# A change to a kernel

A Trainium2 kernel in raw Bass. Each change is traced through the code before it is run; then its result is given, and at the end why.

## The inputs

From the reference program:

~~~python
D_MODEL = 1024
BATCH = 1
SEQ = 512
DEPTH = 1
N_HEADS = 8
HEAD_DIM = 64
ATTN_WIDTH = N_HEADS * HEAD_DIM
KV_LATENT = 128
IDX_HEADS = 4
IDX_DIM = 32
TOPK_MAX = 256
Q_BLOCK = 128
ATTN_SCALE = HEAD_DIM ** -0.5
IDX_W_SCALE = (IDX_HEADS ** -0.5) * (IDX_DIM ** -0.5)
POOL_WINDOWS = (2, 4, 8, 16)
POOL_GROUPS = 4
POOL_GROUP_DIM = 128
POOL_WIDTH = POOL_GROUPS * POOL_GROUP_DIM
N_EXPERTS = 32
TOP_K = 4
D_FF = D_MODEL // 2
MOE_BLOCK = 512
SWIGLU_LIMIT = 7.0
SWIGLU_ALPHA = 1.702
RMS_EPS = 1e-6
COL_WIDTHS = (ATTN_WIDTH, KV_LATENT, IDX_HEADS * IDX_DIM, IDX_DIM, IDX_HEADS, POOL_WIDTH, D_MODEL, D_MODEL)
IN_WIDTH = sum(COL_WIDTHS)
SPLIT_OFFSETS = tuple(int(v) for v in np.cumsum(COL_WIDTHS)[:-1])
kernel_name = 'hybrid_dsa_pool_moe_adaln'
_drawn_inputs = setup_inputs
def setup_inputs(seed: int = 0) -> dict:
    key = jax.random.key(seed)
    ks = jax.random.split(key, 24)
    f32 = jnp.float32
    nrm = lambda k, shp, s: jax.random.normal(k, shp, f32) * s
    D = D_MODEL
    return {
        'x': nrm(ks[0], (BATCH, SEQ, D), 1.0),
        'c': nrm(ks[1], (BATCH, D), 1.0),
        'norm1_g': 1.0 + nrm(ks[2], (DEPTH, D), 0.05),
        'norm2_g': 1.0 + nrm(ks[3], (DEPTH, D), 0.05),
        'w_ada': nrm(ks[4], (DEPTH, D, 6 * D), 0.5 * D ** -0.5),
        'b_ada': nrm(ks[5], (DEPTH, 6 * D), 0.02),
        'w_in': nrm(ks[6], (DEPTH, D, IN_WIDTH), D ** -0.5),
        'kv_norm_g': 1.0 + nrm(ks[7], (DEPTH, KV_LATENT), 0.05),
        'w_uk': nrm(ks[8], (DEPTH, KV_LATENT, N_HEADS, HEAD_DIM), HEAD_DIM ** -0.5),
        'w_uv': nrm(ks[9], (DEPTH, KV_LATENT, N_HEADS, HEAD_DIM), KV_LATENT ** -0.5),
        'w_pool': nrm(ks[10], (DEPTH, POOL_GROUPS, POOL_GROUP_DIM, POOL_GROUP_DIM), POOL_GROUP_DIM ** -0.5),
        'pool_scale': 1.0 + nrm(ks[11], (DEPTH, POOL_WIDTH), 0.1),
        'w_a_up': nrm(ks[12], (DEPTH, ATTN_WIDTH, D), ATTN_WIDTH ** -0.5),
        'w_b_up': nrm(ks[13], (DEPTH, POOL_WIDTH, D), POOL_WIDTH ** -0.5),
        'w_out': nrm(ks[14], (DEPTH, D, D), D ** -0.5),
        'w_router': nrm(ks[15], (DEPTH, D, N_EXPERTS), D ** -0.5),
        'b_router': nrm(ks[16], (DEPTH, N_EXPERTS), 0.01),
        'w_gu': nrm(ks[17], (DEPTH, N_EXPERTS, D, 2 * D_FF), D ** -0.5),
        'b_gu': nrm(ks[18], (DEPTH, N_EXPERTS, 2 * D_FF), 0.02),
        'w_down': nrm(ks[19], (DEPTH, N_EXPERTS, D_FF, D), D_FF ** -0.5),
        'b_down': nrm(ks[20], (DEPTH, N_EXPERTS, D), 0.02),
        'final_g': 1.0 + nrm(ks[21], (D,), 0.05),
    }
def setup_inputs(seed=0):
    import zlib
    import numpy as np
    out = dict(_drawn_inputs(seed))
    spreads = {}
    factors = {'norm1_g': 2.991,
     'kv_norm_g': 4.879,
     'b_router': 11.006,
     'b_gu': 8.0,
     'b_down': 23.288,
     'norm2_g': 2.769}
    for name, (base, spread) in spreads.items():
        noise = np.random.default_rng([zlib.crc32(name.encode()), seed]).standard_normal(out[name].shape)
        drawn = base * np.exp(spread * noise) if base else spread * noise
        out[name] = __import__('jax').numpy.asarray(drawn.astype(out[name].dtype))
    for name, factor in factors.items():
        out[name] = (out[name] * factor).astype(out[name].dtype)
    return out
~~~

## The kernel

This version passes the check below. Parts that the changes do not touch are left out, as marked.

~~~python
# ... lines 1 to 3 stand in the diff
from concourse.alu_op_type import AluOpType as ALU
F32 = mybir.dt.float32
BF16 = mybir.dt.bfloat16
F32R = mybir.dt.float32r
U32 = mybir.dt.uint32
ACT = mybir.ActivationFunctionType
AX = mybir.AxisListType
P = 128
T, D = 512, 1024
C = T // P
KD = D // P
H, HD = 8, 64
# ... lines 16 to 22 left out
NE, TOPK, DFF = 32, 4, 512
KF = DFF // P
LIMIT, ALPHA, EPS = 7.0, 1.702, 1e-6
# ... lines 26 to 35 left out
HIDDEN = -1e30
NOWHERE = 4096.0
# ... lines 38 to 46 stand in the diff
    ctx = ExitStack()
    with ctx:
        def sb(name, shape, dt=F32):
            return ctx.enter_context(nc.sbuf_tensor(name, shape, dt))
        def sem(name):
            return ctx.enter_context(nc.semaphore(name))
        h2_dram = nc.dram_tensor("h2_rows", (T, HX), F32).ap()
# ... lines 54 to 56 left out
        mix = sb("mix", [P, 4096])
# ... lines 58 to 80 left out
        wr = sb("wr", [P, KD, NE])
# ... lines 82 to 84 left out
        nm1 = sb("nm1", [P, C])
        mask = sb("mask", [P, C, NE])
# ... lines 87 to 93 stand in the diff
        cmax = sb("cmax", [P, 1])
# ... lines 95 to 99 left out
        ps = ctx.enter_context(nc.psum_tensor("ps", [P, 8, CH], F32))
# ... lines 101 to 104 left out
        parts.enter_context(nc.sbuf_tensor("parts_gap", [P, 4096], F32))
        h_lo = parts.enter_context(nc.sbuf_tensor("h_lo", [P, KD, T], F32R))
        parts.close()
        X = sb("X", [P, C, D])
        ring3 = sb("ring3", [P, 4096])
        ring = [ring012[:, 0, :], ring012[:, 1, :], ring012[:, 2, :], ring3[:, :]]
        early = ExitStack()
        hT = early.enter_context(nc.sbuf_tensor("hT", [P, KD, T], F32))
        area_b = early.enter_context(nc.sbuf_tensor("area_b", [P, 4096], F32))
# ... lines 114 to 121 stand in the diff
        qT = area_b[:, 2048:4096].rearrange("p (g t) -> p g t", g=PG)
        dT = qT
        h2 = area_a[:, :].rearrange("p (c d) -> p c d", c=C)
# ... lines 125 to 132 left out
        A2b = attn[:, 1024:2048]
        sh2b = attn[:, 2048:3072]
# ... lines 135 to 150 left out
        ss3, rstd3, ss4, rstd4 = (col[:, 32 + 4 * i:36 + 4 * i] for i in range(4))
# ... lines 152 to 155 left out
        OHE = 4
# ... lines 157 to 160 left out
        braw = T3[0:3 * NE, 0:2, :].rearrange("p a t -> p (a t)")
        bres = uvp[0:3 * NE, :, :].rearrange("p a t -> p (a t)")
# ... lines 163 to 169 stand in the diff
        actT = attn[:, 1536:1536 + KF * slots].rearrange("p (k s) -> p k s", k=KF)
# ... lines 171 to 194 left out
        before = [None if n < FR else max(m for m in range(n) if slot_of[m] == slot_of[n])
                  for n in range(len(PIECES))]
# ... lines 197 to 239 left out
        for ch in range(C):
# ... lines 241 to 251 left out
        piece_in = [sem(f"piece_in{i}") for i in range(4)]
# ... lines 253 to 263 left out
        uk_in, uv_in, pool_in, wr_in, bg_in = (sem("uk_in"), sem("uv_in"), sem("pool_in"),
                                               sem("wr_in"), sem("bg_in"))
        brow_in, row_out, rows_in, g2_in = sem("brow_in"), sem("row_out"), sem("rows_in"), sem("g2_in")
        h2_out, wt_out, zero_out = sem("h2_out"), sem("wt_out"), sem("zero_out")
# ... lines 268 to 276 left out
        ss3_ok, h2_ok = sem("ss3_ok"), sem("h2_ok")
        nm_ok, ex_ok, wt_ok = sem("nm_ok"), sem("ex_ok"), sem("wt_ok")
        iug_ok, ius_ok, wc_ok = sem("iug_ok"), sem("ius_ok"), sem("wc_ok")
        pool_steps, dve_steps = sem("pool_steps"), sem("dve_steps")
        up_ok, prod_ok = sem("up_ok"), sem("prod_ok")
        mask_ok, oh_ok, oh_used, idx_ok = sem("mask_ok"), sem("oh_ok"), sem("oh_used"), sem("idx_ok")
        b3_ok = sem("b3_ok")
# ... lines 284 to 294 stand in the diff
        ov_tx, ov_xt, ov_gu, ov_gt, ov_th, ov_av = (sem("ov_" + n) for n in
                                                    ("tx", "xt", "gu", "gt", "th", "av"))
        ov_ta, ov_at, ov_dn, ov_y, ov_add = (sem("ov_" + n) for n in ("ta", "at", "dn", "y", "add"))
        ov_rk, ov_i1, ov_up, ov_wc = (sem("ov_" + n) for n in ("rk", "i1", "up", "wc"))
# ... lines 299 to 303 left out
        def rows(dram):
            return dram.rearrange("(c p) d -> p c d", p=P)
# ... lines 306 to 320 stand in the diff
        BLOCKS = [(kind, m) for kind, count in (("q", 4), ("pool", PG), ("gb", KD), ("ga", KD)) for m in range(count)]
        block_no = {kb: n for n, kb in enumerate(BLOCKS)}
# ... lines 323 to 344 left out
        def turned(b):
            return ps[:, b, :].rearrange("p (k s) -> p k s", k=4)[:, :, 0:slots]
        block = ctx.enter_context(nc.Block())
        @block.sync
        def _(sp):
# ... lines 350 to 354 left out
            def used(n):
                kind, i, _ = PIECES[n]
                if kind == "a":
                    sp.wait_ge(acc_ok, i + 1)
                elif kind in ("wb", "wa"):
                    sp.wait_ge(u_lo_ok, KD if kind == "wb" else 2 * KD)
                elif kind in ("q", "pool", "gb", "ga"):
                    sp.wait_ge(b_lo_ok, block_no[LAST_JOB[kind, i]] + 1)
                else:
                    sp.wait_ge(job_done, number[LAST_JOB[kind, i]] + 1)
            for n, (kind, i, src) in enumerate(PIECES):
                if n >= FR:
                    used(before[n])
                sp.dma_start(piece(kind, i), src).then_inc(piece_in[slot_of[n]], 16)
# ... lines 369 to 400 stand in the diff
                load_rest(i * 2, 0)
# ... lines 402 to 404 left out
            sp.wait_ge(job_done, number["rout", C - 1] + 1)
            sp.dma_start(bdn, b_down[0].rearrange("e (a n) -> e a n", a=2)).then_inc(bd_in, 16)
            sp.dma_start(fgb, spread(final_g)).then_inc(fg_in, 16)
            most = sp.value_load(cmaxi[0:1, 0:1], min_val=0, max_val=T)
            with sp.If(most > slots):
# ... lines 410 to 417 stand in the diff
            for ch in range(C):
                sp.wait_ge(res_ok, ch + 1)
                sp.dma_start(rows(out[0])[:, ch, :], res[:, ch, :]).then_inc(out_done, 16)
            sp.wait_ge(out_done, 16 * C)
        @block.gpsimd
        def _(pool):
            chain = [0]
            def link(ins):
                chain[0] += 1
                ins.then_inc(pool_chain, 1)
                pool.wait_ge(pool_chain, chain[0])
# ... lines 429 to 465 left out
            for h in range(H):
                at = HD * (h % 2)
# ... lines 468 to 480 left out
            for g, w in enumerate(WINDOWS):
# ... lines 482 to 486 left out
                while span < w:
                    dst = win[:, n % 2, :]
# ... lines 489 to 494 left out
                nc.gpsimd.tensor_tensor(dT[:, g, :], dT[:, g, :], apad[:, g, PAD:PAD + T],
                                        ALU.subtract).then_inc(d_ok, 1)
# ... lines 497 to 504 left out
            pool.wait_ge(job_done, number["V", C - 1] + 1)
# ... lines 506 to 511 stand in the diff
            link(nc.gpsimd.tensor_copy(b3[2 * NE:3 * NE, :], bres[2 * NE:3 * NE, :]))
            link(nc.gpsimd.tensor_tensor(braw[2 * NE:3 * NE, :], bres[2 * NE:3 * NE, :],
                                         b3[2 * NE:3 * NE, :], ALU.subtract))
            nc.gpsimd.tensor_copy(b3[2 * NE:3 * NE, :], braw[2 * NE:3 * NE, :]).then_inc(b3_ok, 1)
# ... lines 516 to 521 left out
            pool.wait_ge(by_vec, emptied[number["row", 11]])
# ... lines 523 to 527 left out
            pool.dma_start(sh2b, spread(ada_dram[1])).then_inc(rows_in, 16)
            pool.dma_start(A2b, spread(ada_dram[2])).then_inc(rows_in, 16)
# ... lines 530 to 532 left out
            for ch in range(C):
                pool.wait_ge(h2_ok, ch + 1)
                pool.dma_start(rows(h2_dram)[:, ch, 0:D], h2[:, ch, :]).then_inc(h2_out, 16)
# ... lines 536 to 542 stand in the diff
                                        in_offset=bass.IndirectOffsetOnAxis(ap=iug[0:slots, b:b + 1], axis=0),
                                        bounds_check=last_row, oob_is_err=False).then_inc(done, 16)
            def scatter(b, which, done):
                pool.indirect_dma_start(out=y_dram, in_=Y[0:slots, b, :], in_offset=None,
                                        out_offset=bass.IndirectOffsetOnAxis(ap=which, axis=0),
                                        bounds_check=last_row, oob_is_err=False,
                                        compute_op=ALU.add).then_inc(done, 16)
            pool.wait_ge(h2_out, 16 * C)
            pool.wait_ge(wt_out, 16)
# ... lines 552 to 602 left out
        def _(act):
            chain = [0]
            def link(ins):
                chain[0] += 1
                ins.then_inc(act_chain, 1)
                act.wait_ge(act_chain, chain[0])
# ... lines 609 to 619 left out
            for ch in range(C):
                nc.scalar.activation(xn[:, ch, :], X[:, ch, :], ACT.Copy,
                                     scale=rstd[:, ch:ch + 1]).then_inc(xn_ok, 1)
# ... lines 623 to 688 left out
            for g in range(NGR):
# ... lines 690 to 709 left out
                if g == 0:
                    for i in range(PG):
                        nc.scalar.activation(zT[:, i, :], job("z", i), ACT.Copy,
                                             scale=svT[:, 24 + i:25 + i]).then_inc(by_act, 1)
# ... lines 714 to 725 left out
            for m in range(KD):
                src = job("ga", m)
                if m >= 2:
                    act.wait_ge(by_vec, emptied[number["A", m - 2]])
# ... lines 730 to 743 stand in the diff
                buffer_free(act, ("merged", k))
                nc.scalar.activation(merged_part(k, 0), mT[:, k, :], ACT.Copy)
                nc.scalar.activation(w_out_part(k, 0), piece("wo", 0)[:, k, :], ACT.Copy).then_inc(o_hi_ok, 1)
            def h2T_copy(ch):
                for half in range(2):
                    nc.scalar.activation(h2T[:, 4 * half:4 * half + 4, ch * P:(ch + 1) * P],
                                         job("h2T", 2 * ch + half).rearrange("p (k t) -> p k t", k=4),
                                         ACT.Copy).then_inc(by_act, 1)
            def logits(ch):
                act.wait_ge(wr_in, 32)
# ... lines 754 to 768 left out
            for ch in range(C):
# ... lines 770 to 776 stand in the diff
            def rows_high(e):
# ... lines 778 to 817 stand in the diff
                    with act.Fori(0, NE) as e:
# ... lines 819 to 826 stand in the diff
            act.wait_ge(ss_ok, 1)
# ... lines 828 to 834 left out
        def _(dve):
            chain = [0]
            def link(ins):
                chain[0] += 1
                ins.then_inc(dve_chain, 1)
                dve.wait_ge(dve_chain, chain[0])
# ... lines 841 to 931 left out
            def ada_rows(j):
                r, half = (j - 4) // 2, (j - 4) % 2
                row = small[32 * r:32 * r + 1, 1536 * half:1536 * half + CH]
                v.tensor_tensor(row, job("row", j)[32 * r:32 * r + 1, :], row, ALU.add).then_inc(by_vec, 1)
# ... lines 936 to 955 left out
            def up_low(kind, m):
                dve.wait_ge(u_hi_ok, (KD if kind == "A" else 0) + m + 1)
                at = buffer_of((kind, m))
# ... lines 959 to 1010 left out
            for m in range(KD):
# ... lines 1012 to 1021 left out
                v.tensor_tensor(mT[:, m, :], mT[:, m, :], t, ALU.add).then_inc(by_vec, 1)
                if m < KD - 2:
                    up_low("A", m + 1)
            for k in range(1, KD):
# ... lines 1026 to 1043 stand in the diff
                t = relu[:, ch % 2, :]
                link(v.scalar_tensor_tensor(out=t, in0=b_, scalar=0.5, in1=g1b[:, sl], op0=ALU.mult,
                                            op1=ALU.mult))
                v.tensor_tensor(X[:, ch, sl], X[:, ch, sl], t, ALU.add).then_inc(by_vec, 1)
# ... lines 1048 to 1061 left out
            v.tensor_scalar(nm1[:, :], m8[:, :, 0], -1.0, None, ALU.mult).then_inc(nm_ok, 1)
# ... lines 1063 to 1069 left out
            def token_softmax():
                dve.wait_ge(ex_ok, C)
                link(v.tensor_tensor(wts[:, :, :], ex[:, :, :], mask[:, :, :], ALU.mult))
                link(v.reduce_sum(sm[:, 0, :], wts[:, :, :], axis=AX.X))
# ... lines 1074 to 1081 stand in the diff
                                        scalar=1.0, in1=mask[:, :, :], op0=ALU.add, op1=ALU.mult))
            v.tensor_copy(cmaxi[:, :], cmax[:, :])
            v.tensor_scalar(rankm[:, :, :], rankm[:, :, :], -1.0, None, ALU.add).then_inc(by_vec, 1)
            dve.wait_ge(by_vec, emptied[number["rank", 0]])
            def rows_low(e):
                dve.wait_ge(xh_ok, e + 1)
                for half in range(2):
# ... lines 1089 to 1097 stand in the diff
                link(v.tensor_scalar(ixa[:, 1, lo:lo + n], b_[:, :, 0], float(P), None, ALU.mult))
                link(v.tensor_tensor(ixa[:, 1, lo:lo + n], b_[:, :, 1], ixa[:, 1, lo:lo + n], ALU.add))
                return v.tensor_tensor(idx[:, lo:lo + n], ixa[:, 0, lo:lo + n], ixa[:, 1, lo:lo + n], ALU.add)
            for g in range(NE // OHE):
# ... lines 1102 to 1110 left out
                if g == 1:
# ... lines 1112 to 1124 stand in the diff
                dve.wait_ge(dn_done, e + 1)
                dve.wait_ge(wc_ok, e + 1)
                if reused:
                    dve.wait_ge(y_added, e * 16 - 16)
                for half in range(2):
                    sl = slice(half * CH, (half + 1) * CH)
                    last = v.scalar_tensor_tensor(out=Y[0:slots, b, sl], in0=ps[0:slots, 2 + half, :],
# ... lines 1132 to 1170 stand in the diff
                with dve.Fori(0, OVER) as r:
                    v.tensor_scalar(rankm[:, :, :], rankm[:, :, :], -float(slots), None, ALU.add).then_inc(ov_rk, 1)
                    dve.wait_ge(ov_rk, r + 1)
                    dve.sem_inc(dve_steps, 1)
                    with dve.Fori(0, NE) as e:
# ... lines 1176 to 1184 left out
                        v.tensor_scalar(ixa[:, 1, 0:1], b_[:, 0:1], float(P), None, ALU.mult).then_inc(ov_i1, 1)
                        dve.wait_ge(ov_i1, n * 2 + 1)
# ... lines 1187 to 1203 stand in the diff
                            sl = slice(half * CH, (half + 1) * CH)
                            last = v.scalar_tensor_tensor(out=Y[0:slots, 0, sl], in0=ps[0:slots, 2 + half, :],
# ... lines 1206 to 1230 left out
        def _(pe):
            mm = nc.tensor.matmul
# ... lines 1233 to 1252 left out
            for i in range(8):
# ... lines 1254 to 1256 left out
                for k in range(4):
                    at = (4 * half + k) * P
# ... lines 1259 to 1361 left out
            def branch(kind, m):
# ... lines 1363 to 1365 left out
                at = buffer_of((kind, m))
# ... lines 1367 to 1378 left out
            def h2_turn(ch):
                pe.wait_ge(h2_ok, ch + 1)
                for half in range(2):
                    b_ = start("h2T", 2 * ch + half)
                    for k in range(4):
                        at = (4 * half + k) * P
# ... lines 1385 to 1427 left out
            def turn_rows(b, done):
# ... lines 1429 to 1431 left out
                last.then_inc(done, 1)
            def biases(e, half):
# ... lines 1434 to 1453 stand in the diff
                for e in range(g * OHE, (g + 1) * OHE):
                    b_ = bank("ix", min(g, 1))
                    at = 3 * (e if g == 0 else e - OHE)
# ... lines 1457 to 1465 left out
            pe.wait_ge(xg_in[0], 16)
# ... lines 1467 to 1476 stand in the diff
                for k in range(KF):
                    last = nc.tensor.transpose(ps[:, 6, k * P:k * P + slots], av[:, k * P:(k + 1) * P],
                                               ident[0:slots, 0:slots])
                last.then_inc(done, 1)
            def down(w, done):
                for half in range(2):
                    for k in range(KF):
# ... lines 1484 to 1504 stand in the diff
            expert(1, 1, 0)
# ... lines 1506 to 1509 left out
            pe.wait_ge(wt_ok, 1)
            for ch in range(C):
# ... lines 1512 to 1521 stand in the diff
                    with pe.Fori(0, NE) as e:
# ... lines 1523 to 1527 left out
                        pe.wait_ge(ov_xg, n * 16 + 16)
# ... lines 1529 to 1536 stand in the diff
                        down(down_w[0], ov_dn)
# ... lines 1538 to 1564 left out
~~~

## The check

Each version is built for the chip and then run in the instruction-level simulator with its race detector on. The run must end, and the outputs must be finite and agree with the reference within bounds. A version can fail by a data race, a semaphore race, a deadlock, NaN or inf, wrong values, a read of memory that it has not written, or a refusal by the build. The simulator fills memory that was never written with NaN and refuses most reads of bytes that still belong to an earlier tile.

## Change 1, to the kernel above

~~~diff
--- before.py
+++ after.py
@@ -1,3 +1,4 @@
+import math
 from contextlib import ExitStack
 import concourse.bass as bass
 from concourse import mybir
@@ -38,9 +39,11 @@
 SLOTS = 96
 HX = D + NE
 CH = 512
-GK = 2
-GP = KD // GK
+HK = KD // 2
+KFR = 2
 NG = 4
+SEQ = KD + KFR
+SIG_MAX = 1.0 / (1.0 + math.exp(-ALPHA * LIMIT))
 def trunk(nc, x, c, norm1_g, norm2_g, w_ada, b_ada, w_in, kv_norm_g, w_uk, w_uv, w_pool, pool_scale,
           w_a_up, w_b_up, w_out, w_router, b_router, w_gu, b_gu, w_down, b_down, final_g, out,
           slots=SLOTS):
@@ -87,7 +90,6 @@
         maskh = sb("maskh", [P, C, NE], BF16)
         sm = sb("sm", [P, 2, C])
         wts = sb("wts", [P, C, NE])
-        wth = sb("wth", [P, C, NE])
         rankm = sb("rankm", [P, C, NE])
         ixa = sb("ixa", [P, 2, NE])
         idx = sb("idx", [P, NE], U32)
@@ -114,8 +116,9 @@
         area_a = early.enter_context(nc.sbuf_tensor("area_a", [P, 4096], F32))
         early.close()
         late = sb("late", [P, 4, T])
-        xhl = sb("xhl", [P, 2, KD, P], F32R)[:, :, :, 0:slots]
-        whl = sb("whl", [P, NG, 2, GK, CH], F32R)
+        xhl = sb("xhl", [P, 2, KD, slots], F32R)
+        ahl = sb("ahl", [P, 2, KFR, slots], F32R)
+        whl = sb("whl", [P, NG, 2, D], F32R)
         q_latT = hT
         xn = area_a[:, :].rearrange("p (c d) -> p c d", c=C)
         zT = area_b[:, 0:2048].rearrange("p (g t) -> p g t", g=PG)
@@ -163,7 +166,6 @@
         XG = apad[:, :, :].rearrange("p g t -> p (g t)").rearrange("p (b d) -> p b d", b=2)
         xgT = mix[:, 0:KD * slots].rearrange("p (k s) -> p k s", k=KD)
         Y = mix[:, 1024:3072].rearrange("p (b d) -> p b d", b=2)
-        gt = mix[0:slots, 3072:3584]
         up1 = mix[0:slots, 3584:4096]
         th = attn[0:slots, 512:1024]
         av = attn[0:slots, 1024:1536]
@@ -284,11 +286,12 @@
         act_chain, dve_chain, pool_chain = sem("act_chain"), sem("dve_chain"), sem("pool_chain")
         xg_in = [sem("xg_in0"), sem("xg_in1")]
         tx_done = sem("tx_done")
-        gt_ok, th_ok, av_ok = sem("gt_ok"), sem("th_ok"), sem("av_ok")
+        th_ok, av_ok = sem("th_ok"), sem("av_ok")
         hi_ok, lo_ok = sem("hi_ok"), sem("lo_ok")
         granule_used = sem("granule_used")
         xh_ok, xl_ok = sem("xh_ok"), sem("xl_ok")
         ta_done, actT_ok, dn_done, y_ok = sem("ta_done"), sem("actT_ok"), sem("dn_done"), sem("y_ok")
+        ah_ok, al_ok = sem("ah_ok"), sem("al_ok")
         y_added = sem("y_added")
         ov_go, ov_w, ov_oh, ov_ix, ov_idx, ov_xg = (sem("ov_" + n) for n in
                                                     ("go", "w", "oh", "ix", "idx", "xg"))
@@ -306,15 +309,25 @@
         def spread(row, n=D):
             return row.rearrange("(o n) -> o n", o=1).broadcast_to([P, n])
         def expert_pieces(e):
-            gu = w_gu[0, bass.ds(e, 1), :, :].rearrange("a (k p) n -> p (a k) n", p=P)
-            dn = w_down[0, bass.ds(e, 1), :, :].rearrange("a (k p) n -> p (a k) n", p=P)
-            return gu[:, :, 0:DFF], gu[:, :, DFF:2 * DFF], dn
+            gu = w_gu[0, bass.ds(e, 1), :, :].rearrange("a (p k) n -> p (a k n)", k=KD)
+            dn = w_down[0, bass.ds(e, 1), :, :].rearrange("a (p k) n -> p (a k n)", k=KF)
+            return gu[:, 0:HK * D], gu[:, HK * D:KD * D], dn
         SG, SU, SD = FR - 1, slot_of[NFP - 3], (slot_of[NFP - 2], slot_of[NFP - 1])
-        gate_w, up_w = (ring[s].rearrange("p (k n) -> p k n", k=KD) for s in (SG, SU))
+        gu_w = [ring[s].rearrange("p (k n) -> p k n", k=HK) for s in (SG, SU)]
         down_w = [ring[s].rearrange("p (k n) -> p k n", k=KF) for s in SD]
         front_of = [slot_of.count(s) for s in range(FR)]
         def came(eng, slot, n):
             eng.wait_ge(piece_in[slot], n * 16 + 16 * (front_of[slot] + 1))
+        def up_at(e, i):
+            return i if isinstance(e, int) and e == 0 else e * SEQ - KFR + i
+        def down_at(e, i):
+            return e * SEQ + SEQ - KFR + KD + i
+        def buffer_at(parity, i, down=False):
+            return ((2 + parity) * SEQ + (SEQ - KFR + KD if down else -KFR) + i) % NG
+        def up_buffer(e, parity, i):
+            return i % NG if isinstance(e, int) and e == 0 else buffer_at(parity, i)
+        def gu_part(i):
+            return gu_w[i // HK][:, i % HK, :]
         def front_came(eng, kind, i=0):
             n = place[kind, i]
             eng.wait_ge(piece_in[slot_of[n]], 16 * (slot_of[:n + 1].count(slot_of[n])))
@@ -369,32 +382,32 @@
                 if n == 3:
                     sp.dma_start(kvgb[:, :], spread(kv_norm_g[0], LAT)).then_inc(kvg_in, 16)
                 if n == 5:
-                    sp.dma_start(wr[:, :, :], w_router[0].rearrange("(k p) n -> p k n", p=P)).then_inc(wr_in, 16)
+                    sp.dma_start(wr[:, :, :], w_router[0].rearrange("(p k) n -> p k n", k=KD)).then_inc(wr_in, 16)
                     sp.dma_start(br[:, :], b_router[0].rearrange("(e o) -> e o", o=1)).then_inc(wr_in, 16)
             sp.wait_ge(job_done, number["ga", KD - 1] + 1)
             for ch in range(C):
                 sp.dma_start(X[:, ch, :], rows(x[0])[:, ch, :]).then_inc(x_back[ch], 16)
             srcs = expert_pieces(0)
-            for j, slot, dst in ((1, SU, up_w), (0, SG, gate_w), (2, SD[0], down_w[0])):
+            for j, slot, dst in ((1, SU, ring[SU]), (0, SG, ring[SG]), (2, SD[0], ring[SD[0]])):
                 if j:
                     used(NFP - 4 + j)
                 else:
                     sp.wait_ge(job_done, number["out", 2 * C - 2] + 1)
                 sp.dma_start(dst, srcs[j]).then_inc(piece_in[slot], 16)
             def load_gate(e):
-                sp.wait_ge(lo_ok, e * 2 * GP - GP)
-                sp.dma_start(gate_w, expert_pieces(e)[0]).then_inc(piece_in[SG], 16)
+                sp.wait_ge(lo_ok, up_at(e - 1, HK))
+                sp.dma_start(ring[SG], expert_pieces(e)[0]).then_inc(piece_in[SG], 16)
             def load_rest(e, b, first=False, last=False):
                 if first:
                     used(NFP - 1)
-                    sp.dma_start(down_w[b], expert_pieces(e)[2]).then_inc(piece_in[SD[b]], 16)
-                sp.wait_ge(lo_ok, e * 2 * GP)
-                sp.dma_start(up_w, expert_pieces(e)[1]).then_inc(piece_in[SU], 16)
+                    sp.dma_start(ring[SD[b]], expert_pieces(e)[2]).then_inc(piece_in[SD[b]], 16)
+                sp.wait_ge(lo_ok, up_at(e - 1, KD))
+                sp.dma_start(ring[SU], expert_pieces(e)[1]).then_inc(piece_in[SU], 16)
                 if not last:
                     load_gate(e + 1)
                 if not first:
                     sp.wait_ge(dn_done, e - 1)
-                    sp.dma_start(down_w[b], expert_pieces(e)[2]).then_inc(piece_in[SD[b]], 16)
+                    sp.dma_start(ring[SD[b]], expert_pieces(e)[2]).then_inc(piece_in[SD[b]], 16)
             load_gate(1)
             load_rest(1, 1, first=True)
             with sp.Fori(1, NE // 2 - 1) as i:
@@ -410,8 +423,8 @@
                 with sp.Fori(0, OVER) as r:
                     with sp.Fori(0, NE) as e:
                         sp.wait_ge(ov_go, r * NE + e + 1)
-                        for d_, s_ in zip((gate_w, up_w, down_w[0]), expert_pieces(e)):
-                            sp.dma_start(d_, s_).then_inc(ov_w, 16)
+                        for slot, s_ in zip((SG, SU, SD[0]), expert_pieces(e)):
+                            sp.dma_start(ring[slot], s_).then_inc(ov_w, 16)
             sp.wait_ge(moe_done, 1)
             for ch in range(C):
                 sp.dma_start(Yin[:, ch, :], rows(y_dram)[:, ch, :]).then_inc(y_in[ch], 16)
@@ -506,6 +519,7 @@
             for part in range(3):
                 pool.dma_start(braw[part * NE:(part + 1) * NE, :], b_gu[0]).then_inc(bg_in, 16)
             pool.wait_ge(bg_in, 48)
+            link(nc.gpsimd.tensor_scalar(braw[:, DFF:2 * DFF], braw[:, DFF:2 * DFF], 1.0, 0.0, ALU.add, ALU.add))
             link(nc.gpsimd.tensor_copy(b3, braw))
             link(nc.gpsimd.tensor_tensor(bres, braw, b3, ALU.subtract))
             nc.gpsimd.tensor_copy(b3[NE:2 * NE, :], bres[NE:2 * NE, :])
@@ -536,7 +550,7 @@
             pool.wait_ge(ss3_ok, C)
             pool.dma_start(g2b, spread(ada_dram[3])).then_inc(g2_in, 16)
             pool.wait_ge(wt_ok, 1)
-            pool.dma_start(rows(h2_dram)[:, :, D:HX], wth[:, :, :]).then_inc(wt_out, 16)
+            pool.dma_start(rows(h2_dram)[:, :, D:HX], wts[:, :, :]).then_inc(wt_out, 16)
             last_row = pool.to_reg(T - 1)
             def gather(b, done):
                 pool.indirect_dma_start(out=XG[0:slots, b, :], out_offset=None, in_=h2_dram,
@@ -730,14 +744,19 @@
                 nc.scalar.activation(relu[:, m % 2, :], src, ACT.Tanh, scale=0.5).then_inc(by_act, 1)
                 up_high("A", m)
                 block_high(block_no["ga", m] + 2)
-            def weights_high(e, up, first=False):
-                came(act, SU if up else SG, e)
-                w = up_w if up else gate_w
-                for j in range(GP):
-                    if not first:
-                        act.wait_ge(granule_used, e * 2 * GP + (up * GP + j - NG + 1))
-                    nc.scalar.activation(whl[:, j % NG, 0, :, :], w[:, j * GK:(j + 1) * GK, :],
-                                         ACT.Copy).then_inc(hi_ok, 1)
+            def hi_part(n, buf, part):
+                if not isinstance(n, int) or n >= NG:
+                    act.wait_ge(granule_used, n - NG + 1)
+                nc.scalar.activation(whl[:, buf, 0, :], part, ACT.Copy).then_inc(hi_ok, 1)
+            def up_high_parts(e, parity, lo, hi):
+                for i in range(lo, hi):
+                    if i % HK == 0:
+                        came(act, SU if i else SG, e)
+                    hi_part(up_at(e, i), up_buffer(e, parity, i), gu_part(i))
+            def down_high_parts(e, parity, half_e):
+                came(act, SD[parity], half_e)
+                for i in range(KFR):
+                    hi_part(down_at(e, i), buffer_at(parity, i, down=True), down_w[parity][:, i, :])
             for k in range(KD):
                 front_came(act, "wo", 0)
                 act.wait_ge(by_vec, emptied[number["A", k]])
@@ -770,7 +789,7 @@
                 nc.scalar.activation(ex[:, ch, :], lg[:, ch, 0:NE], ACT.Exp, bias=nm1[:, ch:ch + 1]).then_inc(ex_ok, 1)
             act.wait_ge(h2_out, 16 * C)
             act.wait_ge(zero_out, 16 * 8)
-            weights_high(0, 0, first=True)
+            up_high_parts(0, 0, 0, HK)
             def xgT_copy(ok):
                 nc.scalar.activation(xgT[:, 0:4, :], turned(4), ACT.Copy)
                 nc.scalar.activation(xgT[:, 4:8, :], turned(5), ACT.Copy).then_inc(ok, 1)
@@ -778,40 +797,46 @@
                 act.wait_ge(tx_done, e + 1)
                 nc.scalar.activation(xhl[:, 0, 0:4, :], turned(4), ACT.Copy)
                 nc.scalar.activation(xhl[:, 0, 4:8, :], turned(5), ACT.Copy).then_inc(xh_ok, 1)
-            def tanh_gate(e):
-                act.wait_ge(gt_ok, e + 1)
-                nc.scalar.activation(th, gt, ACT.Tanh, scale=0.5 * ALPHA).then_inc(th_ok, 1)
+            def gate_sigmoid(e):
+                act.wait_ge(granule_used, up_at(e, KD))
+                nc.scalar.activation(th, ps[0:slots, 0, :], ACT.Sigmoid, scale=ALPHA).then_inc(th_ok, 1)
             def token_weights(e, b):
                 nc.scalar.activation(WC[0:slots, b:b + 1], XG[0:slots, b, bass.ds(e + D, 1)], ACT.Copy).then_inc(wc_ok, 1)
             def actT_copy(e):
                 act.wait_ge(ta_done, e + 1)
-                nc.scalar.activation(actT[:, :, :], turned(6), ACT.Copy).then_inc(actT_ok, 1)
-            def expert(e, b, last=False):
-                weights_high(e, 1)
-                tanh_gate(e)
+                nc.scalar.activation(actT[:, KFR:KF, :], turned(6)[:, KFR:KF, :], ACT.Copy).then_inc(actT_ok, 1)
+                nc.scalar.activation(ahl[:, 0, :, :], turned(6)[:, 0:KFR, :], ACT.Copy).then_inc(ah_ok, 1)
+            def expert(e, b, half_e, last=False):
+                up_high_parts(e, b, HK, KD)
+                down_high_parts(e - 1, 1 - b, half_e + b - 1)
                 if not last:
-                    weights_high(e + 1, 0)
+                    up_high_parts(e + 1, 1 - b, 0, 2)
+                gate_sigmoid(e)
+                if not last:
                     rows_high(e + 1)
+                    up_high_parts(e + 1, 1 - b, 2, HK)
                 actT_copy(e)
                 if not last:
                     act.wait_ge(y_ok, e)
                     token_weights(e + 1, 1 - b)
             rows_high(0)
             token_weights(0, 0)
-            weights_high(0, 1)
-            tanh_gate(0)
-            weights_high(1, 0)
+            up_high_parts(0, 0, HK, KD)
+            up_high_parts(1, 1, 0, 2)
+            gate_sigmoid(0)
             rows_high(1)
             token_weights(1, 1)
+            up_high_parts(1, 1, 2, HK)
             actT_copy(0)
-            expert(1, 1)
-            expert(2, 0)
+            expert(1, 1, 0)
+            expert(2, 0, 1)
             with act.Fori(1, NE // 2 - 1) as i:
-                expert(i * 2 + 1, 1)
-                expert(i * 2 + 2, 0)
+                expert(i * 2 + 1, 1, i)
+                expert(i * 2 + 2, 0, i + 1)
             act.wait_ge(wtT_done, 1)
             nc.scalar.activation(wtT, ps[0:NE, 7, :], ACT.Copy).then_inc(wtT_ok, 1)
-            expert(NE - 1, 1, last=True)
+            expert(NE - 1, 1, NE // 2 - 1, last=True)
+            down_high_parts(NE - 1, 1, NE // 2 - 1)
             most = act.value_load(cmaxi[0:1, 0:1], min_val=0, max_val=T)
             with act.If(most > slots):
                 with act.Fori(0, OVER) as r:
@@ -819,8 +844,8 @@
                         n = r * NE + e
                         act.wait_ge(ov_tx, n + 1)
                         xgT_copy(ov_xt)
-                        act.wait_ge(ov_gt, n + 1)
-                        nc.scalar.activation(th, gt, ACT.Tanh, scale=0.5 * ALPHA).then_inc(ov_th, 1)
+                        act.wait_ge(ov_gu, n * 2 + 1)
+                        nc.scalar.activation(th, ps[0:slots, 0, :], ACT.Sigmoid, scale=ALPHA).then_inc(ov_th, 1)
                         act.wait_ge(ov_ta, n + 1)
                         nc.scalar.activation(actT[:, :, :], turned(6), ACT.Copy).then_inc(ov_at, 1)
                         nc.scalar.activation(WC[0:slots, 0:1], XG[0:slots, 0, bass.ds(e + D, 1)], ACT.Copy).then_inc(ov_wc, 1)
@@ -1026,18 +1051,24 @@
                 merged_low(k)
             dve.wait_ge(rows_in, 64)
             link(v.scalar_tensor_tensor(out=A2b, in0=A2b, scalar=1.0, in1=n2b, op0=ALU.add, op1=ALU.mult))
-            def weights_low(e, up, granules=range(GP)):
-                w = up_w if up else gate_w
-                for j in granules:
-                    dve.wait_ge(hi_ok, e * 2 * GP + (up * GP + j + 1))
-                    v.tensor_tensor(whl[:, j % NG, 1, :, :], w[:, j * GK:(j + 1) * GK, :], whl[:, j % NG, 0, :, :],
-                                    ALU.subtract).then_inc(lo_ok, 1)
+            def lo_part(n, buf, part):
+                dve.wait_ge(hi_ok, n + 1)
+                v.tensor_tensor(whl[:, buf, 1, :], part, whl[:, buf, 0, :], ALU.subtract).then_inc(lo_ok, 1)
+            def up_low_parts(e, parity, lo, hi):
+                for i in range(lo, hi):
+                    lo_part(up_at(e, i), up_buffer(e, parity, i), gu_part(i))
+            def down_low_parts(e, parity):
+                for i in range(KFR):
+                    lo_part(down_at(e, i), buffer_at(parity, i, down=True), down_w[parity][:, i, :])
+            def by_k(row):
+                return row.rearrange("p (q k) -> p k q", k=KD)
             def h2_rows(ch):
                 dve.wait_ge(ss3_ok, ch + 1)
                 link(v.reciprocal(rstd3[:, ch:ch + 1], ss3[:, ch:ch + 1]))
-                link(v.scalar_tensor_tensor(out=h2[:, ch, :], in0=X[:, ch, :], scalar=rstd3[:, ch:ch + 1],
-                                            in1=A2b, op0=ALU.mult, op1=ALU.mult))
-                v.tensor_tensor(h2[:, ch, :], h2[:, ch, :], sh2b, ALU.add).then_inc(h2_ok, 1)
+                rows_ = h2[:, ch, :].rearrange("p (k q) -> p k q", k=KD)
+                link(v.scalar_tensor_tensor(out=rows_, in0=by_k(X[:, ch, :]), scalar=rstd3[:, ch:ch + 1],
+                                            in1=by_k(A2b), op0=ALU.mult, op1=ALU.mult))
+                v.tensor_tensor(rows_, rows_, by_k(sh2b), ALU.add).then_inc(h2_ok, 1)
             def x1_half(ch, half):
                 b_ = job("out", 2 * ch + half)
                 sl = slice(half * CH, (half + 1) * CH)
@@ -1074,8 +1105,7 @@
                 link(v.reciprocal(sm[:, 1, :], sm[:, 0, :]))
                 for ch in range(C):
                     last = v.tensor_scalar(wts[:, ch, :], wts[:, ch, :], sm[:, 1, ch:ch + 1], None, ALU.mult)
-                link(last)
-                v.tensor_scalar(wth[:, :, :], wts[:, :, :], 0.5, None, ALU.mult).then_inc(wt_ok, 1)
+                last.then_inc(wt_ok, 1)
             b_ = job("rank")
             v.tensor_reduce(cmax[:, :], b_[:, C * NE:(C + 1) * NE], op=ALU.max, axis=AX.X)
             link(v.scalar_tensor_tensor(out=rankm[:, :, :], in0=b_[:, 0:C * NE].rearrange("p (c e) -> p c e", c=C),
@@ -1089,9 +1119,21 @@
                     ks = slice(4 * half, 4 * half + 4)
                     last = v.tensor_tensor(xhl[:, 1, ks, :], turned(4 + half), xhl[:, 0, ks, :], ALU.subtract)
                 last.then_inc(xl_ok, 1)
-            def gate_limit(e):
-                dve.wait_ge(granule_used, e * 2 * GP + GP)
-                v.tensor_scalar(gt, ps[0:slots, 0, :], LIMIT, None, ALU.min).then_inc(gt_ok, 1)
+            def act_low(e):
+                dve.wait_ge(ah_ok, e + 1)
+                v.tensor_tensor(ahl[:, 1, :, :], turned(6)[:, 0:KFR, :], ahl[:, 0, :, :], ALU.subtract).then_inc(al_ok, 1)
+            def by_f(row):
+                return row.rearrange("s (q k) -> s k q", k=KF)
+            def activate(up_done, th_done, gate, prod, done, n):
+                dve.wait_ge(*up_done)
+                v.tensor_scalar(up1, ps[0:slots, 1, :], LIMIT + 1.0, 1.0 - LIMIT, ALU.min, ALU.max).then_inc(gate, 1)
+                dve.wait_ge(gate, n)
+                dve.wait_ge(*th_done)
+                v.scalar_tensor_tensor(out=up1, in0=th, scalar=SIG_MAX, in1=up1, op0=ALU.min,
+                                       op1=ALU.mult).then_inc(prod, 1)
+                dve.wait_ge(prod, n)
+                v.scalar_tensor_tensor(out=av.rearrange("s (k q) -> s k q", k=KF), in0=by_f(ps[0:slots, 0, :]),
+                                       scalar=LIMIT, in1=by_f(up1), op0=ALU.min, op1=ALU.mult).then_inc(done, 1)
             def token_rows(b_, lo, n):
                 b_ = b_[:, 0:3 * n].rearrange("p (e a) -> p e a", a=3)
                 v.tensor_scalar(ixa[:, 0, lo:lo + n], b_[:, :, 2], -NOWHERE, NOWHERE, ALU.mult, ALU.add)
@@ -1112,13 +1154,11 @@
                     dve.wait_ge(oh_used, 1)
                     token_rows(bank("ix", 0), 0, OHE).then_inc(idx_ok, 1)
                 if g == 2:
-                    weights_low(0, 0)
+                    up_low_parts(0, 0, 0, HK)
                 if g == 3:
                     rows_low(0)
                 if g == 5:
-                    weights_low(0, 1)
-                    gate_limit(0)
-            weights_low(1, 0, range(1))
+                    up_low_parts(0, 0, HK, KD)
             dve.wait_ge(oh_used, NE // OHE)
             token_rows(bank("ix", 1), OHE, NE - OHE).then_inc(idx_ok, 1)
             def weighted(e, b, reused=True):
@@ -1132,39 +1172,32 @@
                                                   scalar=WC[0:slots, b:b + 1], in1=g2b[0:slots, sl],
                                                   op0=ALU.mult, op1=ALU.mult)
                 last.then_inc(y_ok, 1)
-            def expert(e, first=False, last=False):
-                if not first:
-                    weights_low(e, 1)
-                    gate_limit(e)
-                    if not last:
-                        weights_low(e + 1, 0)
-                dve.wait_ge(granule_used, e * 2 * GP + 2 * GP)
-                v.tensor_scalar(up1, ps[0:slots, 1, :], LIMIT, -LIMIT, ALU.min, ALU.max).then_inc(up_ok, 1)
-                dve.wait_ge(up_ok, e + 1)
-                v.scalar_tensor_tensor(out=up1, in0=up1, scalar=1.0, in1=gt, op0=ALU.add,
-                                       op1=ALU.mult).then_inc(prod_ok, 1)
-                if not last and not first:
+            def gated(e):
+                activate((granule_used, up_at(e, KD)), (th_ok, e + 1), up_ok, prod_ok, av_ok, e + 1)
+            def expert(e, b, reused=True, last=False):
+                up_low_parts(e, b, HK, KD)
+                down_low_parts(e - 1, 1 - b)
+                if not last:
+                    up_low_parts(e + 1, 1 - b, 0, 2)
+                gated(e)
+                if not last:
                     rows_low(e + 1)
-                dve.wait_ge(prod_ok, e + 1)
-                dve.wait_ge(th_ok, e + 1)
-                v.scalar_tensor_tensor(out=av, in0=th, scalar=1.0, in1=up1, op0=ALU.add,
-                                       op1=ALU.mult).then_inc(av_ok, 1)
-                if first:
-                    rows_low(e + 1)
-                    weights_low(e + 1, 0, range(1, GP))
+                    up_low_parts(e + 1, 1 - b, 2, HK)
+                weighted(e - 1, 1 - b, reused)
+                act_low(e)
             dve.wait_ge(g2_in, 16)
-            expert(0, first=True)
-            expert(1)
-            weighted(0, 0, reused=False)
-            expert(2)
-            weighted(1, 1, reused=False)
+            up_low_parts(1, 1, 0, 2)
+            gated(0)
+            rows_low(1)
+            up_low_parts(1, 1, 2, HK)
+            act_low(0)
+            expert(1, 1, reused=False)
+            expert(2, 0, reused=False)
             with dve.Fori(1, NE // 2 - 1) as i:
-                expert(i * 2 + 1)
-                weighted(i * 2, 0)
-                expert(i * 2 + 2)
-                weighted(i * 2 + 1, 1)
-            expert(NE - 1, last=True)
-            weighted(NE - 2, 0)
+                expert(i * 2 + 1, 1)
+                expert(i * 2 + 2, 0)
+            expert(NE - 1, 1, last=True)
+            down_low_parts(NE - 1, 1)
             weighted(NE - 1, 1)
             most = dve.value_load(cmaxi[0:1, 0:1], min_val=0, max_val=T)
             with dve.If(most > slots):
@@ -1187,17 +1220,7 @@
                         v.tensor_tensor(ixa[:, 1, 0:1], b_[:, 1:2], ixa[:, 1, 0:1], ALU.add).then_inc(ov_i1, 1)
                         dve.wait_ge(ov_i1, n * 2 + 2)
                         v.tensor_tensor(iug[:, 0:1], ixa[:, 0, 0:1], ixa[:, 1, 0:1], ALU.add).then_inc(ov_idx, 1)
-                        dve.wait_ge(ov_gu, n * 2 + 1)
-                        v.tensor_scalar(gt, ps[0:slots, 0, :], LIMIT, None, ALU.min).then_inc(ov_gt, 1)
-                        dve.wait_ge(ov_gu, n * 2 + 2)
-                        v.tensor_scalar(up1, ps[0:slots, 1, :], LIMIT, -LIMIT, ALU.min, ALU.max).then_inc(ov_up, 1)
-                        dve.wait_ge(ov_up, n * 2 + 1)
-                        v.scalar_tensor_tensor(out=up1, in0=up1, scalar=1.0, in1=gt, op0=ALU.add,
-                                               op1=ALU.mult).then_inc(ov_up, 1)
-                        dve.wait_ge(ov_up, n * 2 + 2)
-                        dve.wait_ge(ov_th, n + 1)
-                        v.scalar_tensor_tensor(out=av, in0=th, scalar=1.0, in1=up1, op0=ALU.add,
-                                               op1=ALU.mult).then_inc(ov_av, 1)
+                        activate((ov_gu, n * 2 + 2), (ov_th, n + 1), ov_up, ov_gt, ov_av, n + 1)
                         dve.wait_ge(ov_wc, n + 1)
                         dve.wait_ge(ov_dn, n + 1)
                         for half in range(2):
@@ -1434,20 +1457,24 @@
                 pe.wait_ge(b3_ok, 1)
                 mm(ps[0:slots, half, :], sel3[:, bass.ds(e, 1)].broadcast_to([3 * NE, slots]), b3[:, half * CH:(half + 1) * CH],
                    start=True, stop=False)
-            def up_half(e, half, w, done):
-                biases(e, half)
-                for k in range(KD):
-                    last = mm(ps[0:slots, half, :], xgT[:, k, :], w[:, k, :], start=False, stop=(k == KD - 1))
-                last.then_inc(done, 1)
-            def up_half_parts(e, half):
-                biases(e, half)
-                for j in range(GP):
-                    pe.wait_ge(lo_ok, e * 2 * GP + (half * GP + j + 1))
-                    for q in range(GK):
-                        k = j * GK + q
-                        for a, b in ((0, 0), (0, 1), (1, 0)):
-                            last = mm(ps[0:slots, half, :], xhl[:, a, k, :], whl[:, j % NG, b, q, :], start=False,
-                                      stop=(k == KD - 1 and a == 1))
+            def up_whole(e, done):
+                for half in range(2):
+                    biases(e, half)
+                    for k in range(KD):
+                        last = mm(ps[0:slots, half, :], xgT[:, k, :], gu_part(k)[:, half * CH:(half + 1) * CH], start=False,
+                                  stop=(k == KD - 1))
+                    last.then_inc(done, 1)
+            def up_parts(e, parity, lo, hi):
+                if lo == 0:
+                    for half in range(2):
+                        biases(e, half)
+                for k in range(lo, hi):
+                    pe.wait_ge(lo_ok, up_at(e, k) + 1)
+                    at = up_buffer(e, parity, k)
+                    for a, b in ((0, 0), (0, 1), (1, 0)):
+                        for half in range(2):
+                            last = mm(ps[0:slots, half, :], xhl[:, a, k, :], whl[:, at, b, half * CH:(half + 1) * CH],
+                                      start=False, stop=(k == KD - 1 and a == 1))
                     last.then_inc(granule_used, 1)
             def places(g):
                 pe.wait_ge(oh_ok, g + 1)
@@ -1467,10 +1494,10 @@
             turn_rows(0, tx_done)
             places(3)
             pe.wait_ge(xl_ok, 1)
-            up_half_parts(0, 0)
+            up_parts(0, 0, 0, HK)
             places(4)
             places(5)
-            up_half_parts(0, 1)
+            up_parts(0, 0, HK, KD)
             places(6)
             places(7)
             def turn_act(done):
@@ -1484,21 +1511,34 @@
                         last = mm(ps[0:slots, 2 + half, :], actT[:, k, :], w[:, k, half * CH:(half + 1) * CH],
                                   start=(k == 0), stop=(k == KF - 1))
                 last.then_inc(done, 1)
+            def down_parts(e, parity, half_e):
+                pe.wait_ge(actT_ok, e + 1)
+                pe.wait_ge(al_ok, e + 1)
+                for i in range(KFR):
+                    pe.wait_ge(lo_ok, down_at(e, i) + 1)
+                    at = buffer_at(parity, i, down=True)
+                    for a, b in ((0, 0), (0, 1), (1, 0)):
+                        for half in range(2):
+                            last = mm(ps[0:slots, 2 + half, :], ahl[:, a, i, :], whl[:, at, b, half * CH:(half + 1) * CH],
+                                      start=(i == 0 and a + b == 0), stop=False)
+                    last.then_inc(granule_used, 1)
+                came(pe, SD[parity], half_e)
+                for k in range(KFR, KF):
+                    for half in range(2):
+                        last = mm(ps[0:slots, 2 + half, :], actT[:, k, :], down_w[parity][:, k, half * CH:(half + 1) * CH],
+                                  start=False, stop=(k == KF - 1))
+                last.then_inc(dn_done, 1)
             def expert(e, b, half_e, first=False, last=False):
                 if not first:
                     pe.wait_ge(xl_ok, e + 1)
-                    for half in range(2):
-                        up_half_parts(e, half)
+                    up_parts(e, b, 0, KD)
                 if not last:
                     pe.wait_ge(xg_in[1 - b], (half_e + b) * 16 + 16)
                     turn_rows(1 - b, tx_done)
                 if not first:
-                    pb = 1 - b
-                    came(pe, SD[pb], half_e + b - 1)
-                    pe.wait_ge(actT_ok, e)
                     if not isinstance(e, int) or e > 1:
                         pe.wait_ge(y_ok, e - 1)
-                    down(down_w[pb], dn_done)
+                    down_parts(e - 1, 1 - b, half_e + b - 1)
                 pe.wait_ge(av_ok, e + 1)
                 turn_act(ta_done)
             expert(0, 0, 0, first=True)
@@ -1512,10 +1552,8 @@
                 last = nc.tensor.transpose(ps[0:NE, 7, ch * P:(ch + 1) * P], wts[:, ch, :], ident[:, :])
             last.then_inc(wtT_done, 1)
             expert(NE - 1, 1, NE // 2 - 1, last=True)
-            pe.wait_ge(actT_ok, NE)
             pe.wait_ge(y_ok, NE - 1)
-            came(pe, SD[1], NE // 2 - 1)
-            down(down_w[1], dn_done)
+            down_parts(NE - 1, 1, NE // 2 - 1)
             most = pe.value_load(cmaxi[0:1, 0:1], min_val=0, max_val=T)
             with pe.If(most > slots):
                 with pe.Fori(0, OVER) as r:
@@ -1529,8 +1567,7 @@
                         turn_rows(0, ov_tx)
                         pe.wait_ge(ov_xt, n + 1)
                         pe.wait_ge(ov_w, n * 48 + 48)
-                        for half, w in enumerate((gate_w, up_w)):
-                            up_half(e, half, w, ov_gu)
+                        up_whole(e, ov_gu)
                         pe.wait_ge(ov_av, n + 1)
                         turn_act(ov_ta)
                         pe.wait_ge(ov_at, n + 1)
~~~

### Trace

1. Hunks in order.
- Header: `GK`, `GP` go; `HK`=4, `KFR`=2, `SEQ`=10, `SIG_MAX` arrive.
- `wth`, `gt` removed. `xhl` is narrowed to 96 slots, `ahl` is new, `whl` is reshaped to four buffers of one 1024-wide row pair.
- Semaphores: `gt_ok` out, `ah_ok`, `al_ok` in.
- Weight views become `(p k)`; new index helpers `up_at`, `down_at`, `buffer_at`.
- SP: `load_gate`, `load_rest` thresholds on `lo_ok`; overflow loads.
- Pool: +1 on the up bias in `braw`; `wts` is stored instead of `wth`.
- ACT: `hi_part` waits on `granule_used`; sigmoid from bank 0; `actT` and `ahl` from bank 6.
- DVE: low parts, permuted `h2`, `activate`, `act_low`.
- PE: `up_parts` (banks 0, 1), `down_parts` (banks 2, 3), last expert.

2. Space in bytes per partition. Before: `xhl` 2·8·128·4 = 8192, `whl` 4·2·2·512·4 = 32768, `wth` 512, total 41472. After: 6144 + 1536 + 32768 = 40448. The footprint shrinks.

3. Do the permuted layouts agree? `h2` position k·128+q receives X column q·8+k through `by_k`. A 128-wide transpose puts q on partitions, and `"a (p k) n -> p (a k n)"` with k=8 places row p·8+k on partition p. `wr` uses `"(p k) n"` too. `av` position k·128+q takes f = q·4+k, matching `w_down` with k=4. Consistent.

4. Is the arithmetic preserved? Earlier: (tanh(αg/2)+1)·(up+1)·g with weight 0.5, that is sigmoid(αg). Now `min(sigmoid(αg), SIG_MAX)` times `min(g, 7)` equals the clamped form, since sigmoid is monotone. The up bias carries +1 and the clamp is `LIMIT + 1.0, 1.0 - LIMIT` = 8, -6. The factor 0.5 disappears with `wth`. The value is the same.

5. Numbering of parts. `up_at(0,i)` = 0..7. `up_at(1,i)` = 10−2+i = 8..15. `down_at(0,i)` = 10−2+8+i = 16, 17. `up_at(2,·)` = 18..25, `down_at(1,·)` = 26, 27, `up_at(3,·)` = 28..35. In general up(e) is 10e−2.., and down(e) is 10e+16, which assumes that up(e+1), at 10e+8..10e+15, lies in between.
ACT order for expert 1: up(1) 4..7 = 12..15, down(0) = 16, 17, up(2) 0..1 = 18, 19, then 20, 21. This is sequential. DVE issues the same order, and PE uses up(1) 8..15 then down(0) 16, 17.
Buffers: `buffer_at(1,0)` = 28%4 = 0 and 8%4 = 0; `buffer_at(0,0)` = 18%4 = 2 and 18%4 = 2; down(0): 36%4 = 0 and 16%4 = 0. Two experts advance by 20, a multiple of 4, so the loop keeps its residues.

6. Middle trip, can it block? For e=2, ACT's `hi_part(28)` waits `granule_used` ≥ 25, inside up(2). `gate_sigmoid(2)` waits up_at(2,8) = 26, the end of up(2). `hi_part(30)` waits 27, which needs PE's first down(1) part. That needs `actT_ok` 2, `al_ok` 2 and `y_ok` 1. ACT `actT_copy(1)` and DVE `weighted(0,...)`, `act_low(1)` precede expert 2 on their queues. It advances.

7. PSUM sharing. ACT reads bank 0 for the sigmoid while DVE reads bank 1. DVE reads bank 0 only after `th_ok`. PE's next `biases` follow `pe.wait_ge(av_ok, e + 1)` of the previous expert. In bank 6, ACT finishes both copies before `ah_ok`, DVE reads after it, and PE writes it again only after `down_parts` has waited `actT_ok` and `al_ok`. Each DVE operation has at most one PSUM tensor input. These accesses are ordered.

8. Does `ahl` get overwritten early? `actT_copy(e)` waits `ta_done` e+1, and PE issues `turn_act` after `down_parts(e-1)`. The Trainium skill's TensorE page says matmuls complete in program order, so this closes. `xhl` is guarded likewise by `tx_done`.

9. SP thresholds. `load_gate(1)` waits `up_at(0,4)` = 4. `load_rest(1,1,first=True)` waits 8. `load_gate(2)` waits `up_at(1,4)` = 12, the count after four low parts of expert 1. The down slot is reloaded after `dn_done` ≥ e−1. These match.

10. The last expert, e = 31. up(31) = 308..315; down(30) = 316, 317. With `last=True` ACT issues no up(32), so 318 high parts have been issued. Next comes `down_high_parts(NE - 1, 1, NE // 2 - 1)`. Which number does its first part take? `down_at(31,0)` = 310 + 10 − 2 + 8 = 326, while the next real number is 318. The gap is exactly the eight parts of the absent up(32).

11. What does that number do? `hi_part` runs `act.wait_ge(granule_used, n - NG + 1)` with n = 326, so it waits for 323. PE increments `granule_used` once per k in `up_parts`, 32·8 = 256, and once per i in `down_parts`, 31·2 = 62 before the final call: 318 in all. The final `down_parts(NE - 1, ...)` would add 2, making 320, still below 323. The old count was eight per expert with thresholds `e * 2 * GP + ...`, which agrees with no other contributor.

12. Could any peer release ACT? DVE's `lo_part(326, ...)` waits `hi_ok` ≥ 327, with `hi_ok` at 318. PE waits `lo_ok` ≥ 327, with `lo_ok` at 318. No one raises `granule_used`, and ACT issues nothing more. Buffer residues agree (326%4 = 318%4 = 2), but only the counts matter to the waits. `dn_done` stops at 31, so the last `weighted` and everything after it never runs.

13. Weighing. Data placement, buffers and PSUM order hold up to expert 31's up and expert 30's down. The unsatisfiable wait of 323 against at most 320 does not depend on the schedule or on the data, and stands before the overflow branch. No earlier fault was found in the printed lines. The forecast is a hang of ACT, DVE and PE at the final down projection.

Verdict before the run: it deadlocks (chance of passing: 3 in 100).

### Result

The version deadlocked.

~~~text
DeadlockException: Deadlock detected!
simulate(): machine quiescent with 44 timeline(s) still parked — deadlock:
  core 0 I-1475: parked on SemWait { wait: SyncWait { sync_type: semaphore, id: 181, ant_name: Some("granule_used"), wait_mode: sem_ge_imm, wait_value: Some(323), wait_reg: None }, receive_overhead_ns: 8 }
  core 0 I-251: parked on SemWait { wait: SyncWait { sync_type: semaphore, id: 212, ant_name: Some("moe_done"), wait_mode: sem_ge_imm, wait_value: Some(1), wait_reg: None }, receive_overhead_ns: 0 }
  core 0 I-2914: parked on SemWait { wait: SyncWait { sync_type: semaphore, id: 179, ant_name: Some("hi_ok"), wait_mode: sem_ge_imm, wait_value: Some(327), wait_reg: None }, receive_overhead_ns: 7 }
  core 0 I-5564: parked on SemWait { wait: SyncWait { sync_type: semaphore, id: 180, ant_name: Some("lo_ok"), wait_mode: sem_ge_imm, wait_value: Some(327), wait_reg: None }, receive_overhead_ns: 29 }
[cut]
~~~

## Trying a fix

Steps 10 to 12 found it: the parked waits granule_used 323, hi_ok 327 and lo_ok 327 all come from down_at(31, 0) = 326. The shared numbering must give 318 there; moe_done only follows. The message is cut after these four.

~~~diff
--- before.py
+++ after.py
@@ -322,5 +322,6 @@
             return i if isinstance(e, int) and e == 0 else e * SEQ - KFR + i
         def down_at(e, i):
-            return e * SEQ + SEQ - KFR + KD + i
+            ahead = 0 if isinstance(e, int) and e == NE - 1 else KD
+            return e * SEQ + SEQ - KFR + ahead + i
         def buffer_at(parity, i, down=False):
             return ((2 + parity) * SEQ + (SEQ - KFR + KD if down else -KFR) + i) % NG
~~~

Expert 31's down parts become 318 and 319. ACT then waits for granule_used 315 and 316, DVE for hi_ok 319 and 320, PE for lo_ok 319 and 320, all reachable. Buffers stay 2 and 3, equal to 318 % 4 and 319 % 4, and no other expert's number moves. The final output and its values were never reached before, so a hidden numerical or late ordering fault is the main risk; a pass is likely. Chance of passing: 85 in 100.

The patched version passed the check.

The run confirms that 318 and 319 let ACT, DVE and PE finish and that the outputs stay within bounds; the patched version was not run on a chip. The patch cures the fault by correcting the numbering. It adds no wait and gives up no overlap or part of the change. The overflow loops do not use `down_at`, and the printed lines show no other place to mend.

## Why change 1 failed

The decisive rule comes from `hi_part`, `lo_part` and `down_parts`: an index must equal the number of parts issued before it. The `KD` in `down_at` is right only where the up parts of expert e+1 come first. Before the change only up parts were counted, eight per expert, so the last expert's numbers relied on no neighbour.

A chip would hang too. The Trainium skill's page on debugging hangs lists unsatisfiable semaphore waits as a cause.

The trace in hindsight. Steps 10 to 12 decided the case and hold. They rest on step 5's numbering (up at 10e−2, down at 10e+16 for the experts before the last), which holds too. The pass of the patched version settles, for the simulator and the inputs of the check, the doubts closed in steps 3 to 9 about layout, arithmetic, PSUM order and `ahl` reuse.

To carry over. When a semaphore threshold is a closed-form index over an interleaved sequence, evaluate it for every iteration in which an interleaved neighbour is skipped, most often the first or the last, and compare it with the increments really issued. Matching buffer residues modulo the ring size do not show that the counts match.
